# A change to a kernel

A Trainium2 kernel in Tile for eight cores. Each change is traced through the code before it is run; then its result is given, and at the end why.

## The inputs

From the reference program:

~~~python
D_MODEL = 2048
BATCH = 1
SEQ = 256
DEPTH = 1
GRID_W = 64
HEAD_DIM = 128
N_HEADS = D_MODEL // HEAD_DIM
N_HEADS_NA = N_HEADS // 4
N_HEADS_DIL = N_HEADS - N_HEADS_NA
W_NA = N_HEADS_NA * HEAD_DIM
W_DIL = N_HEADS_DIL * HEAD_DIM
NA_ROWS = 8
NA_COLS = 16
NA_QCOLS = 16
NA_KCOLS = NA_QCOLS + NA_COLS
DIL_PAIRS = ((128, 1), (512, 4), (2048, 16))
D_FF = 5632
PLE_DIM = 256
ROPE_THETA = 10000.0
EPS = 1e-6
NEG = -1e30
kernel_name = "hymba_style_na_dilated_macaron_encoder"
_drawn_inputs = setup_float32
def setup_float32(seed: int = 0) -> dict:
    key = jax.random.key(0)
    ks = jax.random.split(key, 24)
    D = D_MODEL
    f32 = jnp.float32
    def nrm(k, shape, scale):
        return jax.random.normal(k, shape, f32) * scale
    def gain(k):
        return 1.0 + 0.05 * jax.random.normal(k, (DEPTH, D), f32)
    return {
        "x": nrm(ks[0], (BATCH, SEQ, D), 1.0),
        "p": nrm(ks[1], (DEPTH, BATCH, SEQ, PLE_DIM), 1.0),
        "ffn1_pre_g": gain(ks[2]),
        "ffn1_w_gate": nrm(ks[3], (DEPTH, D, D_FF), D ** -0.5),
        "ffn1_w_up": nrm(ks[4], (DEPTH, D, D_FF), D ** -0.5),
        "ffn1_w_down": nrm(ks[5], (DEPTH, D_FF, D), D_FF ** -0.5),
        "ffn1_post_g": gain(ks[6]),
        "mix_pre_g": gain(ks[7]),
        "w_qkv": nrm(ks[8], (DEPTH, D, 3 * D), D ** -0.5),
        "na_rpb": nrm(ks[9], (DEPTH, N_HEADS_NA, 2 * NA_ROWS - 1, 2 * NA_COLS - 1), 0.1),
        "out_g": gain(ks[10]),
        "w_o": nrm(ks[11], (DEPTH, D, D), D ** -0.5),
        "mix_post_g": gain(ks[12]),
        "ffn2_pre_g": gain(ks[13]),
        "ffn2_w_gate": nrm(ks[14], (DEPTH, D, D_FF), D ** -0.5),
        "ffn2_w_up": nrm(ks[15], (DEPTH, D, D_FF), D ** -0.5),
        "ffn2_w_down": nrm(ks[16], (DEPTH, D_FF, D), D_FF ** -0.5),
        "ffn2_post_g": gain(ks[17]),
        "ple_pre_g": gain(ks[18]),
        "w_ple_gate": nrm(ks[19], (DEPTH, D, D), D ** -0.5),
        "w_ple_proj": nrm(ks[20], (DEPTH, PLE_DIM, D), PLE_DIM ** -0.5),
        "ple_post_g": gain(ks[21]),
    }
def setup_float32(seed=0):
    import zlib
    import numpy as np
    out = dict(_drawn_inputs(seed))
    spreads = {}
    factors = {'ffn2_pre_g': 2.84, 'ffn2_post_g': 4.12, 'ple_pre_g': 18.896, 'ple_post_g': 3.03}
    for name, (base, spread) in spreads.items():
        noise = np.random.default_rng([zlib.crc32(name.encode()), seed]).standard_normal(out[name].shape)
        drawn = base * np.exp(spread * noise) if base else spread * noise
        out[name] = __import__('jax').numpy.asarray(drawn.astype(out[name].dtype))
    for name, factor in factors.items():
        out[name] = (out[name] * factor).astype(out[name].dtype)
    return out
def setup_inputs():
    return {k: jnp.asarray(v).astype(jnp.bfloat16) for k, v in setup_float32(0).items()}
~~~

## The kernel

This version passes the check below. Parts that the changes do not touch are left out, as marked.

~~~python
import ml_dtypes
import numpy as np
import concourse.bass as bass
from concourse import mybir
BF = mybir.dt.bfloat16
F32 = mybir.dt.float32
U16 = mybir.dt.uint16
ACT = mybir.ActivationFunctionType
ALU = mybir.AluOpType
GR = [list(range(8))]
AX = ("core_a", "core_b", "hbm")
D, FF, SEQ, HD = 2048, 704, 256, 128
EPS = 1e-6
# ... lines 14 to 32 left out
    mult = (np.abs(diff) <= 64).astype(np.float64)
# ... lines 34 to 47 left out
    for v, (bias, c, s) in enumerate(((na, np.ones_like(cosd), np.zeros_like(sind)), (dil, cosd, sind))):
# ... lines 49 to 63 left out
def kernel(tc, ins, outs):
# ... lines 65 to 78 left out
    ):
        def ps(shape=(128, 512), dt=F32, tag="A"):
            return psum.tile(list(shape), dt, tag=tag, name="ps" + tag, bufs=6 if tag == "A" else 2)
        def sb(shape, dt, name, tag=None):
            return pool.tile(shape, dt, name=name, tag=tag or name)
        def wk(shape, dt, tag, bufs=2):
            return work.tile(list(shape), dt, tag=tag, name=tag, bufs=bufs)
        def load(dst, src, gate=None):
            d = nc.sync.dma_start(out=dst, in_=src)
            if gate is not None:
                tc.add_manual_dep(
                    d.ins,
                    gate.ins.name,
                    mybir.DependencyInfo(mybir.DependencyClass.Sync, mybir.DependencyReason.DATA),
                    reason="keep the DMA queues free for the exchange",
                )
            return d
        bt = sb([128, 272], BF, "bt")
        ident, ones, sel = bt[:, 0:128], bt[:, 128:256], bt[:, 256:272]
# ... lines 98 to 105 left out
        h1 = sb([128, 6, 256], BF, "h1")
# ... lines 107 to 110 left out
        def warm(n, rows=None):
            p = ps()
            for _ in range(n):
                nc.tensor.matmul(
                    p[:], lhsT=h1[:, 0, 0:128], rhs=h1[:, 0:2, :].rearrange("p a b -> p (a b)"), start=True, stop=True,
                    skip_group_check=True,
                )
# ... lines 118 to 130 left out
        wg, wu = gu_src(0)
# ... lines 132 to 158 left out
        def load_dn(i, c, gate=None):
            w = ins[f"ffn{i + 1}_w_down"][0]
            cs = slice(512 * c, 512 * c + 512)
            load(wdn[i][:, 0:5, cs], w[0:640, cs].rearrange("(k p) f -> p k f", p=128), gate)
            load(wdt[0:64, cs], w[640:704, cs], gate)
        for c in range(4):
            load_dn(0, c)
            if c == 0:
                load_gain(5)
                load(gall[96:98, :], ins["out_g"][0].rearrange("(a p) -> a p", p=128))
        wq = [sb([128, 16, 256], BF, f"wq{i}") for i in range(3)]
        def load_wq(i, base, gate=None, ks=(0, 8)):
            off = nc.sync.snap(pid * 256 + var * (1024 * (i + 1)) + base, min_val=0, max_val=6144 - 256)
            for a in ks:
                load(
                    wq[i][:, a : a + 8],
                    ins["w_qkv"][0].rearrange("(k p) f -> p k f", p=128)[:, a : a + 8, bass.ds(off, 256)],
                    gate,
                )
        load_wq(1, 512, None, (0,))
        tb = sb([128, 2, 256], F32, "tb")
        hl = sb([128, 2, 2, 256], BF, "hl")
        tq = sb([128, 2, 256], F32, "tq")
        rp = sb([128, 2, 2, 4, 64], BF, "rp")
        flip = sb([128, 128], BF, "flip")
        def load_rp():
            for qr in range(4):
                hf, r = qr // 2, qr % 2
                for e in range(2):
                    src = bass.AP(
                        ins["na_rpb"].tensor if hasattr(ins["na_rpb"], "tensor") else ins["na_rpb"],
# ... lines 190 to 192 left out
                    load(rp[64 * r : 64 * r + 64, hf, e], src)
# ... lines 194 to 196 left out
        rb = sb([128, 2, 128], F32, "rb")
        ssx = sb([128, 2, 2], F32, "ssx")
        jks = sb([128, 2, 2048], BF, "jks", "S2")
        warm(7)
        gp = ps((128, 16), BF, "B")
        nc.tensor.transpose(gp[:], g0[:], bt[0:16, 0:16])
        nc.vector.tensor_copy(g0T[:], gp[:])
        def x_sq(hf, c):
            cs = slice(512, 2048) if c else slice(0, 512)
            nc.scalar.activation(jks[:, hf, cs], xs[:, hf, cs], ACT.Square, accum_out=ssx[:, hf, c : c + 1])
        def x_in(hf, d4, step=2):
            tk = slice(128 * hf, 128 * hf + 128)
            tp = ps((128, 4, 128), BF, "B")
            for i in range(4):
                dt = d4 * 4 + i
                nc.tensor.transpose(tp[:, i, :], xs[:, hf, 128 * dt : 128 * dt + 128], ident)
            for i in range(0, 4, step):
                dt = d4 * 4 + i
                nc.vector.tensor_tensor(
                    u0[:, dt : dt + step, tk], tp[:, i : i + step], g0T[:, dt : dt + step].unsqueeze(2).to_broadcast([128, step, 128]), ALU.mult
                )
        def x_rstd():
            sx, lnx = wk([128, 2], F32, "ssb"), wk([128, 2], F32, "lnx")
            nc.vector.tensor_tensor(sx[:], ssx[:, :, 0], ssx[:, :, 1], ALU.add)
            nc.scalar.activation(lnx[:], sx[:], ACT.Ln, bias=eps[:], scale=1.0 / D)
            nc.scalar.activation(rx[:], lnx[:], ACT.Exp, scale=-0.5)
        def x_bc():
            hi, lo = wk([128, 2, 128], BF, "sil", 4), wk([128, 2, 128], BF, "sil", 4)
            p = ps((128, 2, 128), F32, "B")
            for hf in range(2):
                nc.vector.tensor_scalar(hi[:, hf, :], ident, rx[:, hf : hf + 1], None, ALU.mult)
                nc.vector.scalar_tensor_tensor(lo[:, hf, :], ident, rx[:, hf : hf + 1], hi[:, hf, :], ALU.mult, ALU.subtract)
            nc.tensor.matmul(p[:], lhsT=ones, rhs=hi[:], start=True, stop=False)
            nc.tensor.matmul(p[:], lhsT=ones, rhs=lo[:], start=False, stop=True)
            nc.vector.tensor_copy(rb[:], p[:])
# ... lines 232 to 237 left out
        sag = {k: sb([128, 2], BF, f"sag{k[0]}{k[1]}") for k in ((0, 0), (0, 1), (1, 0), (2, 0), (2, 1))}
        utc = [[None, None] for i in range(3)]
        shared = [t[:] for row in [rsr[0], uag[0], yag, list(sag.values())] for t in row]
        with tc.collective(replica_groups=GR, shared_outs=shared, sems=33) as cc:
            sems = list(cc.sems)
            parts = [None, None]
            def send(dst, src, raw=False, **kw):
                s = sems.pop()
# ... lines 246 to 253 left out
            def evac(c, dst, src, r=None):
                if c % 2:
                    return nc.scalar.activation(dst, src, ACT.Copy, scale=1.0 if r is None else r)
                if r is not None:
                    return nc.vector.tensor_scalar(dst, src, r, None, ALU.mult)
                return nc.vector.tensor_copy(dst, src)
            def down_c(i, hf, hh, c, hook=None, at=0, tag="A"):
                if c == 0 and hf == 0:
                    parts[0] = sb([128, 2, D], BF, f"part{i}", "S3" if i else "S2")
                p = ps(tag=tag)
                for j in range(6):
                    nc.tensor.matmul(
                        p[:], lhsT=hh[:, j, 128 * hf : 128 * hf + 128],
                        rhs=wdn[i][:, j, 512 * c : 512 * c + 512] if j < 5 else wdt[:, 512 * c : 512 * c + 512],
                        start=j == 0, stop=j == 5,
                    )
                    if hook is not None and j == at:
                        hook()
                z = evac(c, parts[0][:, hf, 512 * c : 512 * c + 512], p[:], rx[:, hf : hf + 1] if i == 0 else sag[1, 0][:].bitcast(F32) if hf == 0 else None)
                cut = 1 if i == 0 and hf else 2
                if c == cut:
                    a2a(i, hf, 0, 512 * cut + 512)
                elif c == 3:
                    a2a(i, hf, 512 * cut + 512, 2048)
                return z
            def a2a(i, hf, c0, c1):
                cs = slice(c0, c1)
                send(rsr[i][hf][:, cs], parts[0][:, hf, cs], rearrange="R (S t) d -> S (R t) d")
            def ag(i, hf, n, src):
                send(uag[i][hf][:, n], src.rearrange("p a b -> p (a b)"), repeat="R p f -> S p R f")
            def bc_tok(g):
                return g.unsqueeze(2).to_broadcast([128, 16, 16])
            def bc_dt(r):
                return r.unsqueeze(1).to_broadcast([128, 16, 16])
            def rstd(p):
                ln, r = wk([128, 16], F32, "ln"), wk([128, 16], F32, "rstd")
                nc.scalar.activation(ln[:], p, ACT.Ln, bias=eps[:], scale=1.0 / D)
                nc.scalar.activation(r[:], ln[:], ACT.Exp, scale=-0.5)
                return r
            def rstd_dve(p, fill=lambda: None, rows=128, cols=16):
                x, t, r = (wk([128, 16], F32, n)[0:rows, 0:cols] for n in ("ln", "nt", "rstd"))
                I32 = mybir.dt.int32
                nc.vector.tensor_scalar(x, p, 1.0 / D, EPS, ALU.mult, ALU.add)
                nc.vector.tensor_scalar(t.bitcast(I32), x.bitcast(I32), 1, None, ALU.logical_shift_right)
                fill()
                nc.vector.tensor_scalar(r.bitcast(I32), t.bitcast(I32), -1.0, float(0x5F3759DF), ALU.mult, ALU.add)
                for _ in range(2):
                    fill()
                    nc.vector.tensor_tensor(t, r, r, ALU.mult)
                    fill()
                    nc.vector.scalar_tensor_tensor(t, t, -0.5, x, ALU.mult, ALU.mult)
                    fill()
                    nc.vector.scalar_tensor_tensor(r, t, 1.5, r, ALU.add, ALU.mult)
                return r
            def bcast_d(r):
                hi, lo = wk([128, 128], BF, "sil", 4), wk([128, 128], BF, "sil", 4)
                nc.vector.tensor_scalar(hi[:], ident, r, None, ALU.mult)
                nc.vector.scalar_tensor_tensor(lo[:], ident, r, hi[:], ALU.mult, ALU.subtract)
                return hi, lo
            def bcast_p(hl_):
                p = ps((128, 128), F32, "B")
# ... lines 315 to 325 stand in the diff
                    s.late = (i, hf) in sag
                    s.hidden = (i, hf) in ((1, 1), (2, 0))
                def red(s, sq):
                    s.rd = wk([128, 16], F32, "red")
                    nc.vector.tensor_reduce(s.rd[:], sq[:].rearrange("p a t -> p t a"), mybir.AxisListType.X, ALU.add)
                def red1(s):
                    s.red(s.sq)
                def red2(s):
                    s.red(s.sq2)
                def ssum(s, dst, sq, column=False):
                    if s.hidden:
                        if column:
                            nc.tensor.matmul(dst, lhsT=s.rd[:], rhs=ones32[:, 0:1], start=True, stop=True, skip_group_check=True)
# ... lines 339 to 341 left out
                    for dt in range(16):
                        nc.tensor.matmul(
                            dst, lhsT=sq[:, dt, :] if column else ones, rhs=ones[:, 0:1] if column else sq[:, dt, :],
                            start=dt == 0, stop=dt == 15, skip_group_check=True,
                        )
                def R(s, hook=None):
                    i, hf = s.i, s.hf
                    s.p = ps((128, 256), F32, "B")
                    s.fp = s.p[:].rearrange("p (a t) -> p a t", a=16)
                    for dt in range(16):
                        if dt == 12 and hook is not None:
                            hook()
                        nc.tensor.matmul(s.fp[:, dt, :], lhsT=rsr[i][hf][:, 128 * dt : 128 * dt + 128], rhs=sel, start=True, stop=True)
# ... lines 355 to 361 stand in the diff
                def N1(s, hook=None, fill=None):
                    s.N1m()
                    return s.N1r(hook, fill)
                def N1r(s, hook=None, fill=None):
                    i, hf = s.i, s.hf
                    p1 = s.q[:, 0:16]
# ... lines 368 to 395 stand in the diff
                    else:
                        s.ssum(s.q[:, 16:32], s.sq2)
                def N2(s):
                    s.N2m()
                    return s.N2r()
                def N2r(s, fill=lambda: None):
                    i, hf = s.i, s.hf
                    if not s.late:
                        p2 = s.q[:, 16:32]
                        r2 = rstd_dve(p2, fill)
                        us = wk([128, 16, 16], BF, "us", 2)
                        for n in range(2):
                            dd = slice(8 * n, 8 * n + 8)
                            z = nc.vector.tensor_tensor(us[:, dd], s.hg[:, dd], r2.unsqueeze(1).to_broadcast([128, 8, 16]), ALU.mult)
                            ag(i, hf, n, us[:, dd])
                        return z
                    p2 = s.q[0:16, 16:17]
                    s1 = wk([16, 2], BF, "s1", 2)
                    if s.hidden:
                        r = rstd_dve(p2, fill, rows=16, cols=1)
                    else:
                        ln, r = wk([16, 1], F32, "ln1"), wk([16, 1], F32, "r1")
                        nc.scalar.activation(ln[:], p2, ACT.Ln, bias=eps[0:16], scale=1.0 / D)
                        nc.scalar.activation(r[:], ln[:], ACT.Exp, scale=-0.5)
                        r = r[:]
                    z = nc.vector.tensor_scalar(s1[:].bitcast(F32), r, -1.0 if (i, hf) == (2, 0) else 1.0, None, ALU.mult)
                    send(sag[i, hf][:], s1[:], raw=True, repeat="R t f -> S (R t) f")
# ... lines 423 to 432 left out
                def X(s):
                    for a in range(0, 16, 4):
                        s.Xp(a)
            B = [[Boundary(i, hf) for hf in range(2)] for i in range(3)]
            def ut(i, hf, dt):
                return utc[i][hf][:, dt, :]
            acc = [[ps((128, 2, 2, 128)) for _ in range(3)] for _ in range(2)]
            def ffn1(hf, k0, k1, hook=None, at=()):
                for j in range(6):
# ... lines 442 to 447 left out
                    if j in at:
                        hook[at.index(j)]()
            gr, sl = {}, {}
            def am1_gd(hf, t):
                gr[t] = wk([128, 2, 128], F32, "f1", 5)
                nc.vector.tensor_tensor(gr[t][:], acc[hf][t][:, :, 0, :], rb[:, hf].unsqueeze(1).to_broadcast([128, 2, 128]), ALU.mult)
            def am1_ga(hf, t):
                sl[t] = wk([128, 2, 128], BF, "sil", 4)
# ... lines 456 to 463 left out
            def am1_h(hf, t):
                tk = slice(128 * hf, 128 * hf + 128)
                if t < 2:
                    nc.vector.tensor_tensor(h1[:, 2 * t : 2 * t + 2, tk], acc[hf][t][:, :, 1, :], sl[t][:], ALU.mult)
                else:
                    nc.vector.tensor_tensor(h1[:, 4, tk], acc[hf][2][:, 0, 1, :], sl[t][:, 0], ALU.mult)
                    nc.vector.tensor_tensor(h1[0:64, 5, tk], acc[hf][2][64:128, 1, 0, :], sl[t][64:128, 1], ALU.mult)
            x_in(0, 0)
            warm(1)
# ... lines 473 to 491 left out
            nc.scalar.preload_act_table_set("silu_and_others")
# ... lines 493 to 503 left out
            hT = sb([128, 2, 16, 16], F32, "hT")
            gps = ps((128, 98), BF, "B")
# ... lines 506 to 511 left out
            gpost = (gh[:, 0, :], gT[:, 32:48], gh[:, 1, :])
            gpre = (gT[:, 16:32], gT[:, 48:64])
            gple, outg = gT[:, 80:96], gT[:, 96:98]
            xop = ps((128, 16, 32), BF, "B")
            for dt in range(16):
                nc.tensor.transpose(xop[:, dt, :], xo[:, 128 * dt : 128 * dt + 128], bt[0:32, 0:32])
            for hf in range(2):
                nc.vector.tensor_copy(hT[:, hf], xop[:, :, 16 * hf : 16 * hf + 16])
            for c in range(4):
                z = down_c(0, 0, h1, c, tag="A" if c < 3 else "B")
            load(flip[:], ftabs[bass.ds(voff, 128), :])
            load_rp()
            load_wq(1, 512, z, (8,))
            load(tb[:].rearrange("p a b -> p (a b)"), tabs[bass.ds(voff, 128), :])
            load_wq(0, 0)
            load(hl[:].rearrange("p a b c -> p (a b c)"), hltabs[bass.ds(voff, 128), :])
            wo = sb([128, 2, D], BF, "wo", "S1")
            wo_src = ins["w_o"][0].rearrange("(e p) d -> p e d", p=128)
            todo = []
            def fill():
                if todo:
                    todo.pop(0)()
            def late():
                am1_gd(1, 1)
                B[0][0].R()
                am1_ga(1, 1)
                am1_h(1, 1)
            def first():
                am1_g(1, 0)
                am1_h(1, 0)
            ffn1(1, 12, 16, (first, late), (1, 3))
            todo.extend((lambda: am1_g(1, 2), lambda: None, lambda: am1_h(1, 2)))
# ... lines 544 to 553 stand in the diff
            gpl = sb([128, 256], BF, "gpl")
            wgu[1] = sb([128, 16, 2 * FF], BF, "wgu2", "wgu1")
            wdn[1] = sb([128, 5, D], BF, "wd2", "wd1")
            wg, wu = gu_src(1)
            def load_gu2(w, m, c0, c1, ks, n, gate=None):
                for a in ks:
                    load(wgu[1][:, a : a + n, 768 * m + c0 : 768 * m + c1], w[:, a : a + n, c0:c1], gate)
                    gate = None
# ... lines 562 to 571 stand in the diff
                ct, st = (tb[:, 0, tk], tb[:, 1, tk]) if m else (tq[:, 0, tk], tq[:, 1, tk])
                ra, rb = wk([128, 2, 128], F32, "f1", 5), wk([128, 2, 128], F32, "f1", 5)
                nc.vector.tensor_tensor(ra[:], p[:], ct.unsqueeze(1).to_broadcast([128, 2, 128]), ALU.mult)
                for lo, hi in ((0, 64), (64, 0)):
# ... lines 576 to 610 stand in the diff
                    p = ps((128, 256))
                    nc.tensor.matmul(p[:], lhsT=flip[:], rhs=rp[:, hf, e].rearrange("p a b -> p (a b)"), start=True, stop=False, skip_group_check=True)
                    for c in range(2):
# ... lines 614 to 643 stand in the diff
                    for e in range(2):
                        for kt in range(2):
                            nc.tensor.matmul(
                                s.op[:, e, :], lhsT=vt[:, kt, 128 * e : 128 * e + 128], rhs=s.pt[:, 2 * e + kt, :], start=kt == 0, stop=kt == 1
                            )
                    for e in range(2):
                        for kt in range(2):
                            nc.tensor.matmul(
                                dn[:, 128 * e : 128 * e + 128], lhsT=ones, rhs=s.pt[:, 2 * e + kt, :], start=kt == 0, stop=kt == 1
# ... lines 653 to 669 stand in the diff
                    p = ps()
                    for e in range(2):
                        nc.tensor.matmul(p[:], lhsT=s.on[:, e, :], rhs=wo[:, e, 512 * c : 512 * c + 512], start=e == 0, stop=e == 1)
                    z = evac(c, parts[0][:, s.hf, 512 * c : 512 * c + 512], p[:])
                    if c % 2:
# ... lines 675 to 718 stand in the diff
                p = ps((128, 2, 128))
                for m in range(2 if j < 5 else 1):
                    for k in range(16):
                        f = hooks.get(f"at{16 * m + k}")
                        if f is not None:
                            f()
                        nc.tensor.matmul(p[:, m, :], lhsT=gu_lhs(1, j, m, k), rhs=ut(1, hf, k), start=k == 0, stop=k == 15)
                gate_ps[hf, j] = p
            am2_sil = {}
            def am2a(hf, j):
                p = gate_ps[hf, j]
                g = p[:, 0, :]
                if not hf:
                    gr = wk([128, 128], F32, "f1", 5)
                    nc.vector.tensor_tensor(gr[:], g, rb[:, 0, :], ALU.mult)
                    g = gr[:]
                sil = am2_sil[hf, j] = wk([128, 128], BF, "sil", 4)
                if j < 5:
                    nc.scalar.activation(sil[:], g, ACT.Silu)
                else:
                    nc.scalar.activation(sil[64:128], g[0:64], ACT.Silu)
            def am2b(hf, j):
                p, sil, tk = gate_ps[hf, j], am2_sil[hf, j], slice(128 * hf, 128 * hf + 128)
                if j < 5:
                    nc.vector.tensor_tensor(h2[:, j, tk], p[:, 1, :], sil[:], ALU.mult)
                else:
                    nc.vector.tensor_tensor(h2[0:64, 5, tk], p[64:128, 0, :], sil[64:128], ALU.mult)
            def am2(hf, j):
                am2a(hf, j)
                am2b(hf, j)
            hl2 = bcast_d(sag[1, 0][:].bitcast(F32))
# ... lines 750 to 765 stand in the diff
                B[1][1].R()
                B[1][1].red1()
            gu2(0, 3, at4=r11, at28=B[1][1].N1m)
            gu2(0, 4)
            todo.extend((lambda: None, lambda: am2a(0, 3), lambda: None, lambda: am2b(0, 3)))
            B[1][1].N1r(hook=lambda: am2a(0, 4), fill=fill)
            am2b(0, 4)
            gu2(0, 5)
            am2a(0, 5)
            wpg = sb([128, 16, 256], BF, "wpg", "S2")
            for a in range(0, 16, 8):
                load(wpg[:, a : a + 8], ins["w_ple_gate"][0].rearrange("(k p) f -> p k f", p=128)[:, a : a + 8])
            B[1][1].red2()
            am2b(0, 5)
            wk_ = list(range(16))
            def scale1():
                if wk_:
                    k = wk_.pop(0)
                    nc.vector.tensor_scalar(wpg[:, k, :], wpg[:, k, :], gple[:, k : k + 1], None, ALU.mult)
            down_c(1, 0, h2, 0, B[1][1].N2m, 4)
            B[1][1].N2r()
            for c in range(1, 4):
                down_c(1, 0, h2, c)
            for hf in range(2):
                nc.vector.tensor_tensor(ppg[:, hf, :], pp[:, hf, :], gpl[:], ALU.mult)
            B[1][1].X()
            for _ in range(5):
                scale1()
            gu2(1, 0)
            am2(1, 0)
            gu2(1, 1, at8=B[2][0].R)
            B[2][0].red1()
            am2(1, 1)
            gu2(1, 2, at8=lambda: B[2][0].N1(fill=scale1))
            B[2][0].red2()
            am2(1, 2)
            gu2(1, 3)
            am2(1, 3)
            gu2(1, 4, at16=B[2][0].N2m)
            while wk_:
                scale1()
            B[2][0].X()
            B[2][0].N2r()
            am2(1, 4)
            gu2(1, 5)
            am2(1, 5)
            nc.scalar.preload_act_table_set("natural_log_exp_and_others")
            class Ple:
                def __init__(s, hf):
                    s.hf = hf
                def mm(s, n):
                    p = ps((128, 128))
                    for k in range(16):
                        nc.tensor.matmul(p[:], lhsT=ut(2, s.hf, k), rhs=wpg[:, k, 128 * n : 128 * n + 128], start=k == 0, stop=k == 15)
                    if n == 0:
                        s.ys = wk([128, 2, 130], BF, "ys")
                    if s.hf:
                        s.sg = wk([128, 128], BF, "sg")
                        nc.scalar.activation(s.sg[:], p[:], ACT.Sigmoid, scale=sag[2, 1][:].bitcast(F32))
                    else:
                        s.ex = wk([128, 128], F32, "f1", 5)
                        nc.scalar.activation(s.ex[:], p[:], ACT.Exp, scale=sag[2, 0][:].bitcast(F32))
                def y0(s):
                    if not s.hf:
                        nc.vector.tensor_scalar(s.ex[:], s.ex[:], 3.0e38, 1.0, ALU.min, ALU.add)
                        nc.vector.reciprocal(s.ex[:], s.ex[:])
                        s.sg = s.ex
                def y1(s, n):
                    hf, cs = s.hf, slice(128 * n, 128 * n + 128)
                    s.yv = wk([128, 128], BF, "yv")
                    nc.vector.tensor_tensor(s.yv[:], s.sg[:], pp[:, hf, cs], ALU.mult)
                    nc.vector.tensor_tensor(s.ys[:, n, 0:128], s.sg[:], ppg[:, hf, cs], ALU.mult)
                def y2(s, n):
                    junk = wk([128, 128], BF, "junk")
                    z = nc.scalar.activation(junk[:], s.yv[:], ACT.Square, accum_out=s.ys[:, n, 128:130].bitcast(F32))
                    send(yag[s.hf][:, n], s.ys[:, n], raw=True, repeat="R p f -> S p R f")
# ... lines 842 to 847 left out
                def H(s, c0=0, c1=4):
                    s.o = list(s.o)
                    for c in range(c0, c1):
                        p = ps()
                        s.o.append(p)
                        for i in range(4):
                            nc.tensor.matmul(
                                p[:, 128 * i : 128 * i + 128], lhsT=ut(2, s.hf, 4 * c + i), rhs=ident, start=i == 0, stop=False,
                                skip_group_check=True,
                            )
                def F(s, hook=None):
                    hf = s.hf
                    ssy = wk([128, 1], F32, "ssy")
                    nc.vector.tensor_reduce(ssy[:], yag[hf][:, :, :, 128:130].bitcast(F32), mybir.AxisListType.XYZ, ALU.add)
                    if hook is not None:
                        hook()
                    if hf:
                        lny, ry = wk([128, 1], F32, "lny"), wk([128, 1], F32, "ry")
                        nc.scalar.activation(lny[:], ssy[:], ACT.Ln, bias=eps[:], scale=1.0 / D)
                        nc.scalar.activation(ry[:], lny[:], ACT.Exp, scale=-0.5)
# ... lines 868 to 870 left out
                    dg = wk([128, 128], BF, "dg")
                    nc.vector.tensor_scalar(dg[:], ident, ry, None, ALU.mult)
                    s.dg, s.ry = dg, ry
                def ob(s):
                    if parts[1] is None:
# ... lines 876 to 883 left out
                def dve(s, c, r):
                    k = slice(512 * c + 256 * r, 512 * c + 256 * r + 256)
                    nc.vector.scalar_tensor_tensor(
                        s.ob()[:, k].rearrange("p (n f) -> p n f", n=2), yag[s.hf][:, :, 2 * c + r, 0:128], s.ry,
                        s.o[c][:, 256 * r : 256 * r + 256].rearrange("p (n f) -> p n f", n=2), ALU.mult, ALU.add,
                    )
                def store(s, c0, c1, gate=None):
                    load(out[128 * s.hf : 128 * s.hf + 128, c0:c1], s.ob()[:, c0:c1], gate)
            L = [Ple(hf) for hf in range(2)]
            L[0].mm(0)
            down_c(1, 1, h2, 0)
            L[0].y(0)
            for c in range(1, 4):
                down_c(1, 1, h2, c)
            L[0].mm(1)
            L[0].y0()
            B[2][1].R(lambda: L[0].H(0, 2))
            L[0].y1(1)
            warm(2)
            B[2][1].N1(lambda: L[0].y2(1))
            L[0].H(2, 4)
            warm(6)
            B[2][1].N2m()
            warm(3)
            def s1():
                B[2][1].N2r()
                nc.scalar.preload_act_table_set("sigmoid_and_others")
# ... lines 911 to 942 left out
~~~

## The check

Each version is built for the chip and then run in the instruction-level simulator with its race detector on. The run must end, and the outputs must be finite and agree with the reference within bounds. A version can fail by a data race, a semaphore race, a deadlock, NaN or inf, wrong values, a read of memory that it has not written, or a refusal by the build. The simulator fills memory that was never written with NaN and refuses most reads of bytes that still belong to an earlier tile. Tile gives a tile its slot at its first write; tiles of one tag take their slots in the order in which the code first writes them, while other ready work may be reordered; a deadlock over slots is found when the kernel is built. The race detector takes semaphore waits and drains, with what follows from them, as order. Queue order serves between TensorE's matmuls and transposes, except in the row-tile case below; on another engine it does not order a compute instruction's write after an earlier compute instruction's read, whatever the distance. It also counts as data races, when nothing orders them, two engines on one PSUM bank and 32-partition quadrant, reads included; two matmuls from different row tiles of one tiling mode into one bank and quadrant; and two Pool instructions in which different Q7 cores both read or both write the same 16 partitions, the cores being counted from each operand's start partition. A wait on an engine's compute instruction covers its earlier compute instructions. Most reads of SBUF or PSUM bytes last written under another tensor's name are refused, padding included.

## Change 1, to the kernel above

~~~diff
--- before.py
+++ after.py
@@ -315,11 +315,12 @@
                 nc.tensor.matmul(p[:], lhsT=ones, rhs=hl_[0][:], start=True, stop=False)
                 nc.tensor.matmul(p[:], lhsT=ones, rhs=hl_[1][:], start=False, stop=True)
                 return p
-            def rope_tables(hf, p):
+            def rope_k(hf, p):
                 tk = slice(128 * hf, 128 * hf + 128)
-                b = p[:].unsqueeze(1).to_broadcast([128, 2, 128])
-                nc.vector.scalar_tensor_tensor(tq[:, :, tk], tb[:, :, tk], -(HD**-0.5), b, ALU.mult, ALU.mult)
-                nc.vector.tensor_tensor(tb[:, :, tk], tb[:, :, tk], b, ALU.mult)
+                nc.vector.tensor_tensor(tb[:, :, tk], tb[:, :, tk], p[:].unsqueeze(1).to_broadcast([128, 2, 128]), ALU.mult)
+            def rope_q(hf):
+                tk = slice(128 * hf, 128 * hf + 128)
+                nc.vector.tensor_scalar(tq[:, :, tk], tb[:, :, tk], -(HD**-0.5), None, ALU.mult)
             class Boundary:
                 def __init__(s, i, hf):
                     s.i, s.hf = i, hf
@@ -355,7 +356,13 @@
                     s.sq = wk([128, 16, 16], BF, "sq", 4)
                     nc.scalar.activation(s.sq[:], s.fp, ACT.Square)
                     s.fg = wk([128, 16, 16], F32, "fg", 2)
-                    return nc.vector.tensor_tensor(s.fg[:], s.fp, bc_tok(gpost[i]), ALU.mult)
+                    z = nc.vector.tensor_tensor(s.fg[:], s.fp, bc_tok(gpost[i]), ALU.mult)
+                    if s.late and i < 2:
+                        g = gpre[i][:, 0:8].unsqueeze(2).to_broadcast([128, 8, 16])
+                        s.fgg, s.hg0 = wk([128, 8, 16], F32, "fgg"), wk([128, 8, 16], F32, "hg0")
+                        nc.vector.tensor_tensor(s.fgg[:], s.fg[:, 0:8], g, ALU.mult)
+                        nc.vector.tensor_tensor(s.hg0[:], hT[:, hf, 0:8], g, ALU.mult)
+                    return z
                 def N1m(s):
                     s.q = ps((128, 32), F32, "B")
                     s.ssum(s.q[:, 0:16], s.sq)
@@ -368,28 +375,32 @@
                     r = rstd(p1)[:] if fill is None and not s.hidden else rstd_dve(p1, fill or (lambda: None))
                     if hook is not None:
                         hook()
-                    nc.vector.tensor_tensor(s.fg[:], s.fg[:], bc_dt(r), ALU.mult)
+                    def rr(n):
+                        return r.unsqueeze(1).to_broadcast([128, n, 16])
                     s.sq2 = wk([128, 16, 16], BF, "sq", 4)
-                    if i < 2:
-                        nc.vector.tensor_tensor(hT[:, hf], hT[:, hf], s.fg[:], ALU.add)
-                        nc.scalar.activation(s.sq2[:], hT[:, hf], ACT.Square)
-                    if not s.late:
-                        s.hg = wk([128, 16, 16], F32, "hg", 2)
-                        nc.vector.tensor_tensor(s.hg[:], hT[:, hf], bc_tok(gpre[i]), ALU.mult)
-                    else:
+                    if s.late:
                         s.hs = wk([128, 16, 16], BF, "us", 2)
-                        for n in range(2):
-                            dd = slice(8 * n, 8 * n + 8)
-                            if i < 2:
-                                z = nc.vector.tensor_tensor(
-                                    s.hs[:, dd], hT[:, hf, dd], gpre[i][:, dd].unsqueeze(2).to_broadcast([128, 8, 16]), ALU.mult
-                                )
-                            else:
-                                z = nc.vector.tensor_tensor(s.hs[:, dd], hT[:, hf, dd], s.fg[:, dd], ALU.add)
+                    lo, hi = slice(0, 8), slice(8, 16)
+                    if i == 2:
+                        for n, dd in enumerate((lo, hi)):
+                            nc.vector.tensor_tensor(s.fg[:, dd], s.fg[:, dd], rr(8), ALU.mult)
+                            z = nc.vector.tensor_tensor(s.hs[:, dd], hT[:, hf, dd], s.fg[:, dd], ALU.add)
                             ag(i, hf, n, s.hs[:, dd])
-                        if i == 2:
-                            nc.scalar.activation(s.sq2[:], s.hs[:], ACT.Square)
+                        nc.scalar.activation(s.sq2[:], s.hs[:], ACT.Square)
                         return z
+                    if s.late:
+                        nc.vector.tensor_tensor(s.fgg[:], s.fgg[:], rr(8), ALU.mult)
+                        nc.vector.tensor_tensor(s.hs[:, lo], s.hg0[:], s.fgg[:], ALU.add)
+                        ag(i, hf, 0, s.hs[:, lo])
+                    nc.vector.tensor_tensor(s.fg[:], s.fg[:], rr(16), ALU.mult)
+                    nc.vector.tensor_tensor(hT[:, hf], hT[:, hf], s.fg[:], ALU.add)
+                    nc.scalar.activation(s.sq2[:], hT[:, hf], ACT.Square)
+                    if s.late:
+                        z = nc.vector.tensor_tensor(s.hs[:, hi], hT[:, hf, hi], gpre[i][:, hi].unsqueeze(2).to_broadcast([128, 8, 16]), ALU.mult)
+                        ag(i, hf, 1, s.hs[:, hi])
+                        return z
+                    s.hg = wk([128, 16, 16], F32, "hg", 2)
+                    nc.vector.tensor_tensor(s.hg[:], hT[:, hf], bc_tok(gpre[i]), ALU.mult)
                 def N2m(s):
                     if s.late:
                         s.ssum(s.q[0:16, 16:17], s.sq2, True)
@@ -544,10 +555,11 @@
             B[0][0].N1(fill=fill)
             nc.scalar.preload_act_table_set("natural_log_exp_and_others")
             down_c(0, 1, h1, 0)
-            down_c(0, 1, h1, 1)
+            z = down_c(0, 1, h1, 1)
+            load_wq(2, 1024, z, (0,))
             down_c(0, 1, h1, 2, lambda: B[0][0].N2(), 3)
             z = down_c(0, 1, h1, 3)
-            load_wq(2, 1024, z)
+            load_wq(2, 1024, z, (8,))
             load(wo[:, 0], wo_src[:, 0])
             wpp = sb([128, 2, 256], BF, "wpp")
             pin = sb([128, 2, 256], BF, "pin")
@@ -562,10 +574,10 @@
             warm(2)
             qk = [sb([128, 2, 256], BF, f"qk{m}") for m in range(2)]
             vt = sb([128, 2, 256], BF, "vt")
-            def qk_mm(m, hf, e, p, hook=None, at=0):
+            def qk_mm(m, hf, e, p, hooks={}):
                 for k in range(16):
-                    if hook is not None and k == at:
-                        hook()
+                    if k in hooks:
+                        hooks[k]()
                     nc.tensor.matmul(p[:, e, :], lhsT=wq[m][:, k, 128 * e : 128 * e + 128], rhs=ut(0, hf, k), start=k == 0, stop=k == 15)
             def rope(m, hf, p):
                 tk = slice(128 * hf, 128 * hf + 128)
@@ -576,35 +588,14 @@
                     nc.vector.tensor_tensor(
                         rb[lo : lo + 64], p[hi : hi + 64], st[hi : hi + 64].unsqueeze(1).to_broadcast([64, 2, 128]), ALU.mult
                     )
-                nc.vector.tensor_tensor(qk[m][:, :, tk], ra[:], rb[:], ALU.add)
-            def v_mm(hf, hook=None, at=0):
+                return lambda eng=nc.vector: eng.tensor_tensor(qk[m][:, :, tk], ra[:], rb[:], ALU.add)
+            def v_mm(hf, hooks={}):
                 p = ps((128, 256))
                 for k in range(16):
-                    if hook is not None and k == at:
-                        hook()
+                    if k in hooks:
+                        hooks[k]()
                     nc.tensor.matmul(p[:], lhsT=ut(0, hf, k), rhs=wq[2][:, k, :], start=k == 0, stop=k == 15)
                 nc.scalar.activation(vt[:, hf, :], p[:], ACT.Copy, scale=sag[0, hf][:].bitcast(F32))
-            B[0][0].X()
-            pk = ps((128, 2, 128))
-            hl0 = bcast_d(sag[0, 0][:].bitcast(F32))
-            qk_mm(1, 0, 0, pk, lambda: rope_tables(0, bcast_p(hl0)), 12)
-            qk_mm(1, 0, 1, pk, B[0][1].R, 4)
-            pq = ps((128, 2, 128))
-            zz = []
-            def n1():
-                rope(1, 0, pk)
-                B[0][1].N1()
-            qk_mm(0, 0, 0, pq, n1, 4)
-            qk_mm(0, 0, 1, pq)
-            rope(0, 0, pq)
-            v_mm(0, lambda: zz.append(B[0][1].N2()), 2)
-            load(pin[:], ins["p"][0][0].rearrange("(t p) f -> p t f", p=128), zz[0])
-            load(wpp[:], ins["w_ple_proj"][0].rearrange("(k p) f -> p k f", p=128))
-            load(gpl[:], ins["ple_post_g"][0].unsqueeze(0).to_broadcast([128, 256]))
-            load(wo[:, 1], wo_src[:, 1])
-            load_gu2(wg, 0, 0, 256, (0, 8), 8)
-            load_gu2(wu, 1, 0, 256, (0, 8), 8)
-            load_gu2(wg, 0, 256, 704, (0, 4), 4)
             def bias_mm(hf):
                 t = []
                 for e in range(2):
@@ -614,30 +605,27 @@
                         nc.tensor.matmul(p[:], lhsT=ident, rhs=hl[:, c, hf], start=False, stop=False, skip_group_check=True)
                     t.append(p)
                 return t
-            B[0][1].X()
-            hl1 = bcast_d(sag[0, 1][:].bitcast(F32))
-            pk = ps((128, 2, 128))
-            qk_mm(1, 1, 0, pk)
-            sc0 = bias_mm(0)
-            qk_mm(1, 1, 1, pk, lambda: rope_tables(1, bcast_p(hl1)), 4)
-            rope(1, 1, pk)
             class Attention:
                 def __init__(s, hf):
                     s.hf, s.tk = hf, slice(128 * hf, 128 * hf + 128)
-                def S(s):
-                    mx = wk([128, 2], F32, "mx")
-                    s.pr = wk([128, 2, 256], BF, "b1", 4)
+                def Sm(s):
                     for e in range(2):
                         nc.tensor.matmul(s.sc[e][:], lhsT=qk[0][:, e, s.tk], rhs=qk[1][:, e, :], start=False, stop=True, skip_group_check=True)
-                        nc.vector.tensor_reduce(mx[:, e : e + 1], s.sc[e][:], mybir.AxisListType.X, ALU.min)
-                        nc.scalar.activation(s.pr[:, e, :], s.sc[e][:], ACT.Exp, bias=mx[:, e : e + 1], scale=-1.0)
-                def T(s):
+                    s.mx = wk([128, 2], F32, "mx")
+                    s.pr = wk([128, 2, 256], BF, "b1", 4)
                     s.pt = wk([128, 4, 128], BF, "b1", 4)
-                    for e in range(2):
-                        tp = ps((128, 2, 128), BF)
-                        for kt in range(2):
-                            nc.tensor.transpose(tp[:, kt, :], s.pr[:, e, 128 * kt : 128 * kt + 128], ident)
-                        nc.vector.tensor_copy(s.pt[:, 2 * e : 2 * e + 2, :], tp[:])
+                def Se(s, e):
+                    nc.vector.tensor_reduce(s.mx[:, e : e + 1], s.sc[e][:], mybir.AxisListType.X, ALU.min)
+                    nc.scalar.activation(s.pr[:, e, :], s.sc[e][:], ACT.Exp, bias=s.mx[:, e : e + 1], scale=-1.0)
+                def S(s):
+                    s.Sm()
+                    s.Se(0)
+                    s.Se(1)
+                def T(s, e):
+                    tp = ps((128, 2, 128), BF)
+                    for kt in range(2):
+                        nc.tensor.transpose(tp[:, kt, :], s.pr[:, e, 128 * kt : 128 * kt + 128], ident)
+                    nc.vector.tensor_copy(s.pt[:, 2 * e : 2 * e + 2, :], tp[:])
                 def AV(s):
                     s.po, dn = ps((128, 256)), ps((128, 256))
                     s.op = s.po[:].rearrange("p (e q) -> p e q", e=2)
@@ -653,17 +641,19 @@
                             )
                     s.sq, s.sd = wk([128, 256], BF, "sqo", 1), wk([128, 256], BF, "sqd", 1)
                     nc.scalar.activation(s.sq[:], s.po[:], ACT.Square)
-                    nc.scalar.activation(s.sd[:], dn[:], ACT.Square, scale=float(np.sqrt(EPS)))
-                def N(s):
-                    sp2 = ps((128, 256))
-                    nc.tensor.matmul(sp2[:], lhsT=ones, rhs=s.sq[:], start=True, stop=False)
-                    nc.tensor.matmul(sp2[:], lhsT=ones, rhs=s.sd[:], start=False, stop=True)
-                    ln, ro = wk([128, 256], F32, "f1", 5), wk([128, 2, 128], F32, "f1", 5)
-                    nc.scalar.activation(ln[:], sp2[:], ACT.Ln, scale=1.0 / HD)
-                    nc.scalar.activation(ro[:].rearrange("p a b -> p (a b)"), ln[:], ACT.Exp, scale=-0.5)
+                    nc.vector.scalar_tensor_tensor(s.sd[:], dn[:], EPS, dn[:], ALU.mult, ALU.mult)
+                def Nm(s):
+                    s.sp2 = ps((128, 256))
+                    nc.tensor.matmul(s.sp2[:], lhsT=ones, rhs=s.sq[:], start=True, stop=False)
+                    nc.tensor.matmul(s.sp2[:], lhsT=ones, rhs=s.sd[:], start=False, stop=True)
+                def Nr(s):
+                    ln, s.ro = wk([128, 256], F32, "f1", 5), wk([128, 2, 128], F32, "f1", 5)
+                    nc.scalar.activation(ln[:], s.sp2[:], ACT.Ln, scale=1.0 / HD)
+                    nc.scalar.activation(s.ro[:].rearrange("p a b -> p (a b)"), ln[:], ACT.Exp, scale=-0.5)
+                def No(s):
                     s.on = wk([128, 2, 128], BF, "on")
                     for e in range(2):
-                        nc.vector.scalar_tensor_tensor(s.on[:, e, :], s.op[:, e, :], outg[:, e : e + 1], ro[:, e, :], ALU.mult, ALU.mult)
+                        nc.vector.scalar_tensor_tensor(s.on[:, e, :], s.op[:, e, :], outg[:, e : e + 1], s.ro[:, e, :], ALU.mult, ALU.mult)
                 def O(s, c):
                     if s.hf == 0 and c == 0:
                         parts[0] = sb([128, 2, D], BF, "partm", "S3")
@@ -675,44 +665,87 @@
                         a2a(1, s.hf, 512 * c - 512, 512 * c + 512)
                     return z
             T = [Attention(hf) for hf in range(2)]
-            T[0].sc = sc0
-            v_mm(1, T[0].S, 13)
+            def tables(hf, h):
+                rope_k(hf, bcast_p(h))
+            B[0][0].X()
+            pk = ps((128, 2, 128))
+            hl0 = bcast_d(sag[0, 0][:].bitcast(F32))
+            qk_mm(1, 0, 0, pk, {12: lambda: tables(0, hl0)})
+            rope_q(0)
+            qk_mm(1, 0, 1, pk, {4: B[0][1].R})
             pq = ps((128, 2, 128))
-            qk_mm(0, 1, 0, pq)
-            T[0].T()
-            qk_mm(0, 1, 1, pq, T[0].AV, 8)
-            T[0].N()
+            adds = []
+            def n1():
+                adds.append(rope(1, 0, pk))
+                B[0][1].N1()
+            qk_mm(0, 0, 0, pq, {4: n1})
+            qk_mm(0, 0, 1, pq)
+            adds.append(rope(0, 0, pq))
+            T[0].sc = bias_mm(0)
+            v_mm(0, {2: lambda: adds.append(B[0][1].N2())})
+            z = adds.pop()
+            for f in adds:
+                f(nc.gpsimd)
+            load(pin[:], ins["p"][0][0].rearrange("(t p) f -> p t f", p=128), z)
+            load(wo[:, 1], wo_src[:, 1])
+            load(wpp[:], ins["w_ple_proj"][0].rearrange("(k p) f -> p k f", p=128))
+            load(gpl[:], ins["ple_post_g"][0].unsqueeze(0).to_broadcast([128, 256]))
+            load_gu2(wg, 0, 0, 256, (0, 8), 8)
+            load_gu2(wu, 1, 0, 256, (0, 8), 8)
+            load_gu2(wg, 0, 256, 704, (0,), 4)
+            B[0][1].X()
+            hl1 = bcast_d(sag[0, 1][:].bitcast(F32))
+            pk = ps((128, 2, 128))
+            qk_mm(1, 1, 0, pk)
+            qk_mm(1, 1, 1, pk, {6: lambda: tables(1, hl1)})
+            rope(1, 1, pk)()
+            v_mm(1, {12: T[0].S})
+            rope_q(1)
+            pq = ps((128, 2, 128))
+            qk_mm(0, 1, 0, pq, {6: lambda: T[0].T(0), 12: lambda: T[0].T(1)})
+            qk_mm(0, 1, 1, pq, {4: T[0].AV, 13: T[0].Nm})
+            T[0].Nr()
+            add = rope(0, 1, pq)
+            T[0].No()
+            add()
             pp = sb([128, 2, 256], BF, "pp")
             ppg = sb([128, 2, 256], BF, "ppg")
             pT = sb([128, 2, 256], BF, "pT")
-            tp = ps((128, 2, 256), BF)
+            tp = ps((128, 2, 256), BF, "B")
             for hf in range(2):
                 for c in range(2):
                     nc.tensor.transpose(tp[:, c, 128 * hf : 128 * hf + 128], pin[:, hf, 128 * c : 128 * c + 128], ident)
-            warm(2)
-            for c in range(4):
-                z = T[0].O(c)
             nc.scalar.activation(pT[:], tp[:], ACT.Copy)
-            load_gu2(wg, 0, 256, 704, (8, 12), 4, z)
-            load_gu2(wu, 1, 256, 640, (0,), 4)
+            T[1].sc = bias_mm(1)
+            T[0].O(0)
+            T[1].Sm()
+            T[0].O(1)
+            T[1].Se(0)
+            T[1].Se(1)
+            T[0].O(2)
+            z = T[0].O(3)
+            load_gu2(wg, 0, 256, 704, (4, 8), 4, z)
+            T[1].T(0)
+            T[1].T(1)
             for hf in range(2):
                 p = ps((128, 256))
                 for c in range(2):
                     nc.tensor.matmul(p[:], lhsT=pT[:, c, 128 * hf : 128 * hf + 128], rhs=wpp[:, c, :], start=c == 0, stop=c == 1)
                 nc.scalar.activation(pp[:, hf, :], p[:], ACT.Copy)
-            rope(0, 1, pq)
-            warm(1)
+            T[1].AV()
+            warm(2)
             B[1][0].R()
-            warm(1)
-            B[1][0].N1()
-            T[1].sc = bias_mm(1)
-            warm(4)
+            T[1].Nm()
+            B[1][0].N1(T[1].Nr)
+            warm(5)
+            T[1].No()
             z = B[1][0].N2()
-            load_gu2(wu, 1, 256, 640, (4, 8, 12), 4, z)
+            nc.scalar.preload_act_table_set("silu_and_others")
+            load_gu2(wg, 0, 256, 704, (12,), 4, z)
+            load_gu2(wu, 1, 256, 640, (0, 4, 8, 12), 4)
             load(wgu[1][:, :, 704:768], wu[:, :, 640:704])
             load_dn(1, 0)
-            T[1].S()
-            warm(4)
+            warm(5)
             B[1][0].X()
             gate_ps = {}
             def gu2(hf, j, **hooks):
@@ -750,16 +783,15 @@
             def rb2():
                 p = bcast_p(hl2)
                 nc.vector.tensor_copy(rb[:, 0, :], p[:])
-            gu2(0, 0, at8=T[1].T, at14=rb2, at26=T[1].AV)
-            gu2(0, 1, at10=T[1].N)
-            nc.scalar.preload_act_table_set("silu_and_others")
+            gu2(0, 0, at14=rb2)
+            am2(0, 0)
+            gu2(0, 1)
+            am2(0, 1)
             for c in range(4):
                 zo = T[1].O(c)
             load_dn(1, 1, zo)
             load_dn(1, 2)
             load_dn(1, 3)
-            am2(0, 0)
-            am2(0, 1)
             gu2(0, 2)
             am2(0, 2)
             def r11():
~~~

### Trace

1. The hunks, in order.
 - `rope_tables` becomes `rope_k` (scales `tb` in place by PSUM `p`) and `rope_q` (`tq` from `tb`).
 - `N1m`'s predecessor gains `fgg` and `hg0`, F32 [128,8,16], two bufs each.
 - `N1r` is reordered: the low half of `hs` is sent early.
 - `load_wq(2, ...)` is split into (0,) and (8,).
 - `qk_mm` and `v_mm` take hook dicts; `rope` returns its final add, engine selectable.
 - `Attention` is split into Sm/Se/T(e)/AV/Nm/Nr/No; `sd` moves from ScalarE to VectorE.
 - The schedule is rewritten: two adds go to GpSimd, `tp` moves to PSUM tag B, T[1]'s attention moves before `B[1][0].X()`, and the `wgu` loads are regrouped.
 - T[1]'s hooks leave `gu2(0, 0)`; `am2(0, 0)` and `am2(0, 1)` move ahead of T[1].O.

2. Tables. `rope_k` gives tb' = tb*b on columns `tk`; `rope_q` gives tq = -(HD**-0.5)*tb'. The old tq was tb*(-(HD**-0.5))*b, the same product. For hf=0, `tables(0, hl0)` runs at k=12 of `qk_mm(1, 0, 0)`, then `rope_q(0)`, then `rope(0, 0, pq)`. For hf=1, `rope_q(1)` follows `tables(1, hl1)` and precedes `rope(0, 1, pq)`. Each half is scaled once, since `tk` is 0:128 or 128:256. This closes.

3. Early half. Late boundaries with i<2 are (0,0), (0,1) and (1,0). With g = gpre, fgg = fg*g and hg0 = hT*g, so `s.hs[:, lo]` = hT*g + r*fg*g = g*(hT + r*fg). Does `hg0` see the old hT? It is traced in the `fg` block, before `nc.vector.tensor_tensor(hT[:, hf], hT[:, hf], s.fg[:], ALU.add)`; Tile orders that write after the read. Does `fgg` see the unscaled `fg`? The multiply of `fg` by `rr(16)` is also traced later. The high half reads the updated hT. `gpre` is defined before `late` calls `B[0][0].R`. For i=2 each half of `fg` is scaled once, then added, then `sq2` reads all of `hs`. For (1,1), neither late nor i=2, `hg` is still produced. The number of `ag` sends is unchanged, two per boundary, so the 33 semaphores are consumed in the same count.

4. The adds list. `n1` appends rope(1,0)'s lambda, then rope(0,0)'s is appended, then the hook at k=2 of `v_mm(0, ...)` appends N2's instruction. `adds.pop()` therefore returns the instruction, and the loop issues two GpSimd adds. Operands are `ra` and `rb` (F32, SBUF) and `qk[m]` (BF, SBUF); GpSimd may touch all of them. All start at partition 0, so each Q7 core stays on its own 16 partitions. Tag f1 has five slots: four are held by the two ropes, and nothing between them and the adds takes f1 (N1 and N2 use ln, rstd, ln1, r1). Rope(1,1) takes the fifth and then one freed by an add already traced. No cycle.

5. Readers of `qk`. `T[0].S` is hooked at k=12 of `v_mm(1)`. It reads `qk[0][:, e, 0:128]` (GpSimd add) and `qk[1][:, e, 0:256]`, whose halves come from the GpSimd add and `rope(1, 1, pk)()`. All are traced before, under the same tile name. T[1].Sm needs rope(0,1): `add()` is called before `T[1].sc = bias_mm(1)`.

6. PSUM tag A, six banks. In first-write order: pk0, pq0, sc0a, sc0b, v0, pk1, then v1 reuses pk0, pq1 reuses pq0. At `T[0].T(0)` the scores have been read by Se, and v0, pk1 are evacuated. Then tp0, tp1, po, dn follow; po lives until No, dn until `sd`, pq1 until rope(0,1). At Nm, live are pq1, po, dn and sp2: four. Then two T[1] scores, one O tile each: at most three or four live. T[1]'s po, dn, sp2 and the warm tiles also fit. Every release depends only on work traced earlier, so no slot cycle appears.

7. Tag B, two banks: `bcast_p`, R's `p`, N1's `q` come in turn for B[0][1]; the third takes the bank released by `rope_k`. The later `tp` is read by the pT copy before R and q of B[1][0] need both banks. The body of `Xp`, which X calls, is left out but X's calls keep their relation to N2.

8. Accumulation bits. The bias group opens each score bank with start=True, and `Sm` adds with start=False much later. Does another start clear that bank? Each score tile owns its whole bank while live, so nothing clears it. In `pq`, the e=1 start clears bits of the finished e=0 group; values stay.

9. The new `sd`: `nc.vector.scalar_tensor_tensor(s.sd[:], dn[:], EPS, dn[:], ALU.mult, ALU.mult)`. Both tensor inputs are the PSUM tile `dn`. The Trainium skill, "PSUM — Partial Sum Buffer", says a VectorE instruction may take at most one tensor input from PSUM, and that with two the second is read as zeros without an error. This breaks the rule. Consequence under that statement: `sd` = 0, so `sp2` holds only the sum of po². The correct term is EPS*dn², making the normaliser mean(o²)+1e-6 with o = po/dn. With v of order one averaged over at most 256 keys, mean(o²) is around 0.004 or more, so dropping 1e-6 moves the result by about 1e-4 relative, below bf16 rounding. Ln still gets a positive input. If the simulator multiplies properly, the value is the old one. A build refusal would be a failure, but the stated behaviour is silent.

10. Weights. wg columns 256:704 arrive for a = 0, then 4 and 8, then 12; wu 256:640 for 0, 4, 8, 12, and 640:704 in one load. Columns 0:256 use a = 0 and 8 with n=8. `wq[2]` gets a=0 and a=8. All rows are covered before `gu2` and `v_mm`.

11. T[1] tail. Nm precedes the `N1(T[1].Nr)` hook, which Nr's Ln needs; No follows and writes `on` before `T[1].O` in the last hunk. f1 holds ln and ro there only. `am2a(0, 0)` reads `rb[:, 0]`, written by rb2 at k=14 of `gu2(0, 0)`. b1 has four slots for pr0, pt0, pr1, pt1.

12. Space. The new tags cost 2*512*2 = 2048 bytes per partition; the total cannot be formed from the printed lines.

13. Forecast. Data flow, slots and bits hold. The riskiest access is `dn` read twice from PSUM; by the skill it yields zeros silently, and the eps term it loses is far below tolerance. A pass is the likelier outcome, with a build refusal of that operand pair as the main risk.

Verdict before the run: it passes the check (chance of passing: 60 in 100).

### Result

The version was refused by the build.

~~~text
AssertionError: scalar_tensor_tensor: in0 and in1 cannot both be in PSUM; an instruction reads at most one non-scalar input from PSUM (copy one to SBUF first)
~~~

## Trying a fix

Step 9 found it: in the `s.sd` line of `AV`, in0 and in1 of `scalar_tensor_tensor` are both the PSUM tile `dn`, as the message says. To keep the square on VectorE as a product of two tensors, the repair must supply one operand from SBUF; staging in `s.sd` does this without a new tile.

~~~diff
--- before.py
+++ after.py
@@ -642,5 +642,6 @@
                     s.sq, s.sd = wk([128, 256], BF, "sqo", 1), wk([128, 256], BF, "sqd", 1)
                     nc.scalar.activation(s.sq[:], s.po[:], ACT.Square)
-                    nc.vector.scalar_tensor_tensor(s.sd[:], dn[:], EPS, dn[:], ALU.mult, ALU.mult)
+                    nc.vector.tensor_scalar(s.sd[:], dn[:], EPS, None, ALU.mult)
+                    nc.vector.tensor_tensor(s.sd[:], s.sd[:], dn[:], ALU.mult)
                 def Nm(s):
                     s.sp2 = ps((128, 256))
~~~

The first instruction reads only `dn` from PSUM; the second reads `s.sd` from SBUF and `dn` from PSUM, so each has one PSUM input. The in-place write is elementwise and Tile orders the pair. One extra bf16 rounding touches only the small eps term. No tile is added. The main risk is a second fault hidden by the build refusal, such as the space total or an ordering in the rewritten schedule. Chance of passing: 77 in 100.

The patched version passed the check.

The run confirms that the split pair builds and that the rest of the change passes the check; the patched version was not run on a chip. The patch cures the fault: each instruction reads `dn` once and the square stays on VectorE. It gives up the single instruction, adding a second VectorE instruction and one bf16 rounding of EPS*dn before the last multiply. An operand from SBUF is needed only if the square stays on VectorE as a product of two tensors: the ScalarE `activation` that stood there before the change needs none.

## Why change 1 failed

The deciding rule is that one instruction takes at most one non-scalar input from PSUM. The message states it, and the Trainium skill's page "PSUM — Partial Sum Buffer" gives the same limit for VectorE. The same tile given twice counts as two inputs; the immediate `EPS` does not count. Before the change, the ScalarE `activation` with `ACT.Square` named `dn` as its only tensor input, and that protected the line.

On a chip. The build refuses this version, so no program exists and nothing reaches a chip.

The trace in hindsight. Step 9 found the right line and the right rule, then left the outcome open. It wrote "This breaks the rule" and went on to "A build refusal would be a failure, but the stated behaviour is silent." The skill page speaks of what the chip does with such an instruction; that does not show that a builder lets it through. The check itself lists a refusal by the build among the ways a version fails.

The estimate in step 9 that losing the epsilon term is harmless was tested by no run and had no part in the result, although step 13 leaned on it. Step 13 named the refusal as the main risk, yet ranked a certain breach of a hardware rule below a pass.

To carry over. When a change gives a VectorE operation two tensor inputs, as when a square moves there from a one-input ScalarE `activation`, check where both live. At most one may be in PSUM, and the same PSUM tile given twice counts as two; this builder refused that here.
